# A change to a kernel

A Trainium2 kernel in raw Bass. Each change is traced through the code before it is run; then its result is given, and at the end why.

## The inputs

From the reference program:

~~~python
D_MODEL = 1024
BATCH = 1
SEQ = 1024
DEPTH = 2
GRID_W = 64
CTX_LEN = 256
D_MIX = D_MODEL
HEAD_DIM = 64
A_WIDTH = D_MIX // 2
A_HEADS = A_WIDTH // HEAD_DIM
A_KV_HEADS = A_HEADS // 4
A_GROUP = A_HEADS // A_KV_HEADS
B_WIDTH = D_MIX // 4
B_GROUPS = B_WIDTH // HEAD_DIM
CHUNK = 128
C_WIDTH = D_MIX // 4
C_HEADS = C_WIDTH // HEAD_DIM
C_QK_DIM = HEAD_DIM // 2
D_FF = 256 * ((8 * D_MODEL // 3 + 255) // 256)
CONV_W = 3
Q_BLOCK = 128
ROPE_THETA = 10000.0
EPS = 1e-6
N_MOD = 6
IN_SIZES = (A_WIDTH, A_KV_HEADS * HEAD_DIM, A_KV_HEADS * HEAD_DIM,
            B_WIDTH, B_WIDTH,
            C_WIDTH, C_WIDTH, C_WIDTH)
IN_SPLITS = tuple(int(s) for s in np.cumsum(IN_SIZES)[:-1])
D_IN = int(sum(IN_SIZES))
kernel_name = "hybrid_headgroup_dit_block"
_drawn_inputs = setup_inputs
def setup_inputs(seed: int = 0) -> dict:
    key = jax.random.key(seed)
    ks = jax.random.split(key, 26)
    nrm = lambda k, shp: jax.random.normal(k, shp, jnp.float32)
    L, D = DEPTH, D_MODEL
    return {
        "x": nrm(ks[0], (BATCH, SEQ, D)),
        "c": nrm(ks[1], (BATCH, D)),
        "ctx": nrm(ks[2], (BATCH, CTX_LEN, D)),
        "c_ctx": nrm(ks[3], (D,)),
        "w_mod": nrm(ks[4], (L, D, N_MOD * D)) * (0.5 * D ** -0.5),
        "b_mod": nrm(ks[5], (L, N_MOD * D)) * 0.01,
        "g_pre_mix": 1.0 + 0.02 * nrm(ks[6], (L, D)),
        "g_post_mix": 1.0 + 0.02 * nrm(ks[7], (L, D)),
        "w_in": nrm(ks[8], (L, D, D_IN)) * D ** -0.5,
        "gq_a": 1.0 + 0.02 * nrm(ks[9], (L, HEAD_DIM)),
        "gk_a": 1.0 + 0.02 * nrm(ks[10], (L, HEAD_DIM)),
        "gv_b": 1.0 + 0.02 * nrm(ks[11], (L, B_WIDTH)),
        "w_s": nrm(ks[12], (L, B_GROUPS, CHUNK, CHUNK)) * CHUNK ** -0.5,
        "b_s": nrm(ks[13], (L, B_GROUPS, CHUNK)) * 0.02,
        "lam_q1": nrm(ks[14], (L, C_QK_DIM)) * 0.1,
        "lam_k1": nrm(ks[15], (L, C_QK_DIM)) * 0.1,
        "lam_q2": nrm(ks[16], (L, C_QK_DIM)) * 0.1,
        "lam_k2": nrm(ks[17], (L, C_QK_DIM)) * 0.1,
        "g_sub_c": 1.0 + 0.02 * nrm(ks[18], (L, HEAD_DIM)),
        "w_out": nrm(ks[19], (L, D_MIX, D)) * D_MIX ** -0.5,
        "g_pre_ffn": 1.0 + 0.02 * nrm(ks[20], (L, D)),
        "g_post_ffn": 1.0 + 0.02 * nrm(ks[21], (L, D)),
        "w_up": nrm(ks[22], (L, D, 2 * D_FF)) * D ** -0.5,
        "w_conv": nrm(ks[23], (L, CONV_W, 2 * D_FF)) * CONV_W ** -0.5,
        "b_conv": nrm(ks[24], (L, 2 * D_FF)) * 0.02,
        "w_down": nrm(ks[25], (L, D_FF, D)) * D_FF ** -0.5,
    }
def setup_inputs(seed=0):
    import zlib
    import numpy as np
    out = dict(_drawn_inputs(seed))
    spreads = {}
    factors = {'g_pre_mix': 6.336,
     'g_post_mix': 6.464,
     'gq_a': 8.0,
     'gk_a': 8.0,
     'gv_b': 8.0,
     'b_s': 8.0,
     'lam_q1': 8.0,
     'lam_k1': 6.3,
     'lam_q2': 5.409,
     'lam_k2': 3.505,
     'g_sub_c': 55.915,
     'g_pre_ffn': 5.271,
     'g_post_ffn': 7.007,
     'b_conv': 5.467}
    for name, (base, spread) in spreads.items():
        noise = np.random.default_rng([zlib.crc32(name.encode()), seed]).standard_normal(out[name].shape)
        drawn = base * np.exp(spread * noise) if base else spread * noise
        out[name] = __import__('jax').numpy.asarray(drawn.astype(out[name].dtype))
    for name, factor in factors.items():
        out[name] = (out[name] * factor).astype(out[name].dtype)
    return out
~~~

## The kernel

This version passes the check below. Parts that the changes do not touch are left out, as marked.

~~~python
from contextlib import ExitStack
import numpy as np
import concourse.bass as bass
from concourse import mybir
F32 = mybir.dt.float32
F32R = mybir.dt.float32r
ALU = mybir.AluOpType
ACT = mybir.ActivationFunctionType
AX = mybir.AxisListType.X
P = 128
DEPTH = 2
D = 1024
SEQ = 1024
CTX_LEN = 256
GRID_W = 64
HD = 64
AH = 8
# ... lines 18 to 20 left out
CH = 4
CD = HD // 2
DFF = 2816
D_IN = 2048
N_MOD = 6
EPS = 1e-6
ROPE_THETA = 10000.0
KD = D // P
CT = CTX_LEN // P
NT = (CTX_LEN + SEQ) // P
# ... lines 31 to 33 left out
SHIFT_MIX, SCALE_MIX, GATE_MIX, SHIFT_FFN, SCALE_FFN, GATE_FFN = range(N_MOD)
LAM_INIT = [0.8 - 0.6 * float(np.exp(-0.3 * l)) for l in range(DEPTH)]
KV_COLS = [(1536, 2048, 0), (512, 768, 512)]
KV_N = 768
# ... lines 38 to 52 left out
QW_AT = 49056
QW_END = 143360
Y_AT = 151456
# ... lines 56 to 61 left out
    for width, at in ((HD, 0), (CD, HD)):
# ... lines 63 to 71 left out
def skewed(e, n, stages, ahead):
    last = max(lag for lag, _ in stages)
    assert ahead % 2 == 0 and n % 2 == 0 and ahead >= last
    for s in range(ahead):
        for lag, stage in stages:
# ... lines 77 to 83 left out
        for lag, stage in stages:
# ... lines 85 to 94 left out
class Phase:
    def __init__(self, nc, name):
        self.nc, self.name, self.ctx, self.sems = nc, name, ExitStack(), []
# ... lines 98 to 104 left out
    def sb(self, name, shape, dt=F32):
        return self.ctx.enter_context(self.nc.sbuf_tensor(f"{self.name}_{name}", shape, dt))
# ... lines 107 to 112 left out
    def within(self, arena):
        at, end = arena[0], arena[0] + arena[1]
        def place(name, shape, dt=F32):
            nonlocal at
            tile = self.nc.alloc_sbuf_tensor_at(f"{self.name}_{name}", shape, dt, offset=at)
            at += 4 * int(np.prod(shape[1:]))
            assert at <= end
            return tile
        return place
    def ps(self, name, shape, dt=F32):
        return self.ctx.enter_context(self.nc.psum_tensor(f"{self.name}_{name}", shape, dt))
# ... lines 124 to 129 stand in the diff
        self.dram, self.cols, self.n = dram.rearrange("(k p) c -> k p c", p=P), cols, n
        self.raw = ph.sb("w_raw", [P, self.RING, n])
        self.hi, self.lo = ph.sb("w_hi", [P, KD, n], F32R), ph.sb("w_lo", [P, KD, n], F32R)
        self.loaded = [ph.sem(f"w_loaded{i}") for i in range(self.RING)]
        self.hi_done, self.lo_done = ph.sem("w_hi_done"), ph.sem("w_lo_done")
    def sync(self, e):
        for k in range(KD):
            slot = k % self.RING
            if k >= self.RING:
                e.wait_ge(self.lo_done, k - self.RING + 1)
            for a, b, at in self.cols:
                e.dma_start(self.raw[:, slot, at:at + b - a], self.dram[k, :, a:b]).then_inc(self.loaded[slot], 16)
    def scalar(self, e):
        for k in range(KD):
            slot = k % self.RING
            e.wait_ge(self.loaded[slot], 16 * len(self.cols) * (k // self.RING + 1))
            e.copy(self.hi[:, k, :], self.raw[:, slot, :]).then_inc(self.hi_done, 1)
    def vector(self, e):
        for k in range(KD):
            e.wait_ge(self.hi_done, k + 1)
            e.tensor_tensor(self.lo[:, k, :], self.raw[:, k % self.RING, :], self.hi[:, k, :], ALU.subtract).then_inc(self.lo_done, 1)
    def ready(self, e, k):
        e.wait_ge(self.lo_done, k + 1)
class NormTurn:
    def __init__(self, ph, c, which, hT_d, t0):
        self.c, self.which, self.hT_d, self.t0 = c, which, hT_d, t0
        self.xn = ph.sb("xn", [P, 2, D])
        self.ss, self.ms, self.rs = (ph.sb(f"nt_{n}", [P, 2]) for n in ("ss", "ms", "rs"))
        self.tp = ph.ps("hT_turn", [P, KD, P])
        self.hf = ph.sb("hf", [P, 2, KD, P])
        self.hs = ph.sb("hs", [P, 2, 2, KD, P], F32R)
        self.ss_done, self.ms_done, self.rs_done = (ph.sem(f"nt_{n}") for n in ("ss_done", "ms_done", "rs_done"))
        self.xn_done = ph.sem("nt_xn_done")
        self.turned = ph.sem("nt_turned")
        self.mod_done = ph.sem("nt_mod_done")
        self.hi_done = ph.sem("nt_hi_done")
        self.lo_done = ph.sem("nt_lo_done")
        self.stored = [ph.sem("hT_stored0"), ph.sem("hT_stored1")]
# ... lines 168 to 218 left out
class Setup:
    def __init__(self, ph, l, c, inp, bank=None):
        self.l, self.c, self.inp = l, c, inp
# ... lines 222 to 229 left out
        for at, src in ((V_GMIX, inp["g_pre_mix"][l].rearrange("(r f) -> r f", f=P)),
                        (V_GFFN, inp["g_pre_ffn"][l].rearrange("(r f) -> r f", f=P)),
                        (V_TAP, inp["w_conv"][l].rearrange("w (r f) -> (w r) f", f=P)),
                        (V_BCONV, inp["b_conv"][l].rearrange("(r f) -> r f", f=P)),
                        (V_BS, inp["b_s"][l])):
# ... lines 235 to 244 left out
        l, c, inp = self.l, self.c, self.inp
        e.wait_ge(self.zeroed, 1)
        for at, n, src in self.pieces:
# ... lines 248 to 285 left out
class Modulation:
# ... lines 287 to 289 left out
    def __init__(self, ph, cs, inp, mod_d, groups, ring, accs, one_bank=False):
        self.one_bank = one_bank
        self.cs, self.mod_d, self.groups, self.ring, self.accs = cs, mod_d, groups, ring, accs
        self.sel, self.bias = ph.sb("m_sel", [P, 24, 32]), ph.sb("m_bias", [P, self.CW])
        self.zeroed, self.bias_in, self.sel_done = (ph.sem(f"m_{m}") for m in ("zeroed", "bias_in", "sel_done"))
        self.b_v = inp["b_mod"].rearrange("l (r c) -> (l r) c", c=self.CW)
        self.wm = ph.sb("m_wm", [P, ring, self.GRP, self.CW])
        self.rows = ph.sb("m_rows", [P, 2, self.CW])
        self.acc = ph.ps("m_acc", [P, accs, self.CW])
        self.turn = self.acc[:, 0, :].rearrange("p (b f) -> p b f", f=P) if one_bank else ph.ps("m_turn", [P, 4, P])[:, :, :]
        self.w_in = [ph.sem(f"m_w_in{i}") for i in range(ring)]
        self.w_used, self.rows_done, self.turned, self.ab_done = (ph.sem(f"m_{m}") for m in ("w_used", "rows_done", "turned", "ab_done"))
        self.stored = {gi: ph.sem(f"m_stored{gi}") for gi, (_, g) in enumerate(groups) if any(kind == "gate" for kind, _, _ in self.USES[g])}
        self.w_v = inp["w_mod"].rearrange("l (k p) (g j c) -> l g k p j c", p=P, g=self.NG, j=self.GRP)
        self.chunks = KD * len(groups)
        self.abs = [sum(2 for kind, _, _ in self.USES[g] if kind != "gate") for _, g in groups]
# ... lines 306 to 450 left out
class QueryLoads:
    HEAD = 4
    def __init__(self, nc, ph, l, c, x_of, w_in, tiles):
        self.c, self.x_of, self.tiles, self.w_v = c, x_of, tiles, w_in.rearrange("(k p) c -> p k c", p=P)
        place = QW_AT
        def at(name, shape, dt=F32, keep=False):
            nonlocal place
            tile = nc.alloc_sbuf_tensor_at(f"qw{l}_{name}", shape, dt, offset=place)
            if not keep:
                place += -(-4 * int(np.prod(shape[1:])) // 32) * 32
            assert place <= QW_END
            return tile
        self.x = at("x", [P, 2, D])
        self.ss, self.ms, self.rs = (at(f"n_{m}", [P, 2]) for m in ("ss", "ms", "rs"))
        self.w_raw = at("w_raw", [P, KD, Q_N], keep=True)
        self.w_lo, self.w_hi = at("w_lo", [P, KD, Q_N], F32R), at("w_hi", [P, KD, Q_N], F32R)
        self.sqj = at("sqj", [P, D])
        self.x_stored = ph.sem(f"qw{l}_x_stored")
        self.x_in, self.w_loaded = [ph.sem(f"qw{l}_x_in{i}") for i in range(2)], [ph.sem(f"qw{l}_w_loaded{i}") for i in range(KD // 2)]
        self.w_hi_done, self.w_lo_done = ph.sem(f"qw{l}_w_hi_done"), ph.sem(f"qw{l}_w_lo_done")
        self.ss_done, self.stat_done, self.xn_done = ph.sem(f"qw{l}_ss_done"), ph.sem(f"qw{l}_stat_done"), ph.sem(f"qw{l}_xn_done")
# ... lines 472 to 474 left out
        for a, b, at in Q_COLS:
# ... lines 476 to 496 left out
    def split_lo(self, e, k):
        e.wait_ge(self.w_hi_done, k + 1)
        e.tensor_tensor(self.w_lo[:, k, :], self.w_raw[:, k, :], self.w_hi[:, k, :], ALU.subtract).then_inc(self.w_lo_done, 1)
def front_phase(nc, l, c, ql, hT_d, q_d, y_d, rope_in, tiles, n_queries, ahead, kl):
    N, NQ = len(tiles), n_queries
    with Phase(nc, f"fr{l}") as ph:
# ... lines 503 to 506 left out
        raw = ph.sb("raw", [P, 2, AH * HD + 2 * CH * CD])
# ... lines 508 to 517 left out
        hp = ph.ps("hT_turn", [P, KD, P])
# ... lines 519 to 521 left out
        h_turned, mod_done, hi_done, lo_done = (ph.sem(m) for m in ("h_turned", "mod_done", "hi_done", "lo_done"))
# ... lines 523 to 582 left out
        def _(e):
            def hi(i, h):
# ... lines 585 to 759 left out
        def _(e):
# ... lines 761 to 768 left out
            def lo(i, h):
                u, ks = i % 2, slice(4 * h, 4 * h + 4)
# ... lines 771 to 863 left out
class KeyLoads:
    def __init__(self, nc, ph, w_in, hT_d, order):
        self.w_raw, self.w_lo = ph.pair("w_raw", "w_lo", [P, KD, KV_N])
        self.w_hi = nc.alloc_sbuf_tensor_at(f"{ph.name}_w_hi", [P, KD, KV_N], F32R, offset=KVW_AT)
        self.hs = nc.alloc_sbuf_tensor_at(f"{ph.name}_hs", [P, 2, 2, KD, P], F32R, offset=KVH_AT)
        self.w_v, self.hT_d, self.order = w_in.rearrange("(k p) c -> p k c", p=P), hT_d, order
        self.loaded, self.h_in = ph.sem("kvw_loaded"), [ph.sem("h_in0"), ph.sem("h_in1")]
        self.w_hi_done, self.w_lo_done = ph.sem("w_hi_done"), ph.sem("w_lo_done")
    def first(self, e):
        for a, b, at in KV_COLS:
# ... lines 874 to 879 left out
    def split_lo(self, e, k):
        e.wait_ge(self.w_hi_done, k + 1)
        e.tensor_tensor(self.w_lo[:, k, :], self.w_raw[:, k, :], self.w_hi[:, k, :], ALU.subtract).then_inc(self.w_lo_done, 1)
def kv_phase(nc, l, c, kl, hT_d, rope_in, fq, mod_of, setup_of, gk_in):
    N = NT
# ... lines 885 to 892 left out
    with Phase(nc, f"kv{l}") as ph:
# ... lines 894 to 896 left out
        ph.sb("place", [P, (KVH_END - ph.next_place()) // 4])
        assert ph.next_place() == KVH_END
        kv = ph.ps("kv", [P, 2, 1024])
        raw = ph.sb("raw", [P, 2, KV_N])
# ... lines 901 to 911 left out
        mm_done = ph.sem("mm_done")
# ... lines 913 to 1045 left out
        def _(e):
            def post_k(r):
# ... lines 1048 to 1075 left out
                e.tensor_tensor(stC[:, :, 1], kcr[:, u].unsqueeze(2).broadcast_to(wide), stC[:, :, 0], ALU.subtract).then_inc(post, 1)
# ... lines 1077 to 1091 left out
class FirstQueries:
    def __init__(self, nc, ph, l, stage, q_d, block):
        self.c_at = ph.next_place()
        self.quA = nc.alloc_sbuf_tensor_at(f"al{l}_quA", [P, 2, 8, P], F32R, offset=stage[0])
        self.quC = nc.alloc_sbuf_tensor_at(f"al{l}_quC", [P, 2, 8, P], F32R, offset=self.c_at)
        self.q_d, self.block = q_d, block
        self.qA_in, self.qC_in = [ph.sem(f"qA_in{i}") for i in range(2)], [ph.sem(f"qC_in{i}") for i in range(2)]
    def load_a(self, e, u):
# ... lines 1100 to 1106 stand in the diff
    HEAD = [0, 1, 4, 5, 2, 3, 6, 7]
    END = NS + 10
    HEADK, MID, MAIN_C = 1024, 256, 1536
    assert NK == HEADK + MID and MAIN_C == NK + MID
    WHOLE = {0: (0, 3), 1: (3, 6), 2: (6, NT)}
# ... lines 1112 to 1126 left out
        at, done = {}, 0
# ... lines 1128 to 1138 left out
    for n in range(END):
# ... lines 1140 to 1144 left out
        turns += [("TA", n - 1, 2)] if 0 <= n - 1 < NS and 2 in groups_a(n - 1) else []
        turns += [("TC", key_c(n), 2)] if key_c(n) is not None and 2 in groups_c(key_c(n)) else []
        turns += [("OC", unit_at(n, O_C), 0)] if unit_at(n, O_C) is not None else []
# ... lines 1148 to 1155 stand in the diff
        quA, quC, qA_in, qC_in = fq.quA, fq.quC, fq.qA_in, fq.qC_in
        yA, yC = st("yA", [P, 2, AH * HD]), st("yC", [P, 2, 4, HD])
        oTA, oTC = st("oTA", [P, 2, P]), st("oTC", [P, P])
        oc, sq = st("oc", [P, 4, HD]), st("sq", [P, 4, HD])
        prA, prC = ph.sb("prA", [P, 4, NK]), ph.sb("prC", [P, 3, NK])
# ... lines 1161 to 1169 left out
        maxA, maxC = ph.sem("maxA"), ph.sem("maxC")
# ... lines 1171 to 1239 left out
        def _(e):
# ... lines 1241 to 1326 left out
            for n in range(END):
# ... lines 1328 to 1358 left out
                    turn_a(n - 1, 2)
                if 2 in by_c:
# ... lines 1361 to 1366 stand in the diff
                e.wait_ge(sA_done, n + 1)
                if n >= 4:
                    e.wait_ge(tA_done, turnsA[n - 4])
                w = keys_of(n) * P
                e.tensor_scalar(prA[:, n % 4, 0:w], S[:, 0:w], -1.0, None, ALU.mult, ALU.min, nmA[:, n % 4:n % 4 + 1]).then_inc(maxA, 1)
            def max_c(n):
# ... lines 1373 to 1380 left out
                e.tensor_scalar(dst, S[:, at:at + w], -1.0, None, ALU.mult, ALU.min, nmC[:, n % 6:n % 6 + 1]).then_inc(maxC, 1)
# ... lines 1382 to 1442 left out
            for n in range(END):
# ... lines 1444 to 1462 left out
                if n < NS:
                    max_c(n)
                if unit_at(n, O_C) is not None:
                    finish_c(unit_at(n, O_C))
                if 0 <= n - 1 < NS:
# ... lines 1468 to 1474 stand in the diff
            def combine(k):
                unit, j, w = k // 2 % 4, k % 2, keys_of(2 * k) * P
# ... lines 1477 to 1497 left out
            for n in range(END):
                if octet_at(n, 15) is not None:
# ... lines 1500 to 1505 stand in the diff
                u = n // 4
                e.wait_ge(maxA, n + 1)
# ... lines 1508 to 1512 left out
            def exp_c(n):
                k, sub, u = n // 2, n % 2, n // 4
                e.wait_ge(maxC, n + 1)
# ... lines 1516 to 1522 left out
            def pa_out(n, g):
# ... lines 1524 to 1528 left out
                e.copy(ptA[:, ka:kb, pair % 3, n % 2, :], bank("TA", n, g)[:, 0:kb - ka, :]).then_inc(outA_act, 1)
            def pc_out(k):
# ... lines 1531 to 1535 left out
                e.copy(ptC[:, ka:kb, u % 2, k % 2, :], bank("TC", k, 0)[:, 0:kb - ka, :]).then_inc(outC_act, 1)
            def oT_a(u):
# ... lines 1538 to 1540 left out
                e.copy(oTA[:, :, :], bank("PVA", u, 0)[:, 0:2]).then_inc(oTA_done, 1)
            def oT_c(u):
# ... lines 1543 to 1545 left out
                e.copy(oTC[:, :], bank("PVC", u, 0)[:, 0]).then_inc(oTC_done, 1)
            for n in range(END):
# ... lines 1548 to 1555 left out
                if unit_at(n, PV_C) is not None:
                    oT_c(unit_at(n, PV_C))
                if n < NS:
# ... lines 1559 to 1565 stand in the diff
        self.y = nc.alloc_sbuf_tensor_at(f"wo{l}_y", [P, 2, D], F32, offset=Y_AT)
        self.y_in = [ph.sem(f"wo{l}_y_in{u}") for u in range(2)]
        self.raw = nc.alloc_sbuf_tensor_at(f"wo{l}_w_raw", [P, KD, D], F32, offset=WO_AT)
        self.lo = nc.alloc_sbuf_tensor_at(f"wo{l}_w_lo", [P, KD, D], F32R, offset=WO_AT)
        self.hi = nc.alloc_sbuf_tensor_at(f"wo{l}_w_hi", [P, KD, D], F32R, offset=WO_AT + 4 * KD * D)
# ... lines 1571 to 1576 stand in the diff
        for i in range(KD // 2):
            e.dma_start(self.raw[:, 2 * i:2 * i + 2, :], self.w_v[:, 2 * i:2 * i + 2, :]).then_inc(self.loaded[i], 16)
    def split_hi(self, e, k):
        e.wait_ge(self.loaded[k // 2], 16)
        e.copy(self.hi[:, k, :], self.raw[:, k, :]).then_inc(self.hi_done, 1)
# ... lines 1582 to 1592 stand in the diff
        self.raw = nc.alloc_sbuf_tensor_at(f"up{l}_u_raw", [P, 2, KD, P], F32, offset=U_AT)
        self.hi = nc.alloc_sbuf_tensor_at(f"up{l}_u_hi", [P, 2, KD, P], F32R, offset=U_AT + 8 * KD * P)
        self.lo = nc.alloc_sbuf_tensor_at(f"up{l}_u_lo", [P, 2, KD, P], F32R, offset=U_AT + 16 * KD * P)
        self.loaded, self.hi_done = [ph.sem(f"up{l}_in{s}") for s in range(2)], ph.sem(f"up{l}_hi_done")
        self.up_v = inp["w_up"][l].rearrange("(k p) (s c) -> p k s c", p=P, s=2)
    def first(self, e):
        for s in range(2):
            e.dma_start(self.raw[:, s], self.up_v[:, :, s, 0:P]).then_inc(self.loaded[s], 16)
    def split_hi(self, e, s):
        e.wait_ge(self.loaded[s], 16)
        e.copy(self.hi[:, s], self.raw[:, s]).then_inc(self.hi_done, 1)
    def split_lo(self, e, s):
        e.wait_ge(self.hi_done, s + 1)
        e.tensor_tensor(self.lo[:, s], self.raw[:, s], self.hi[:, s], ALU.subtract)
def gates(ph, inp, mod_d, l, which_gate, g_name, G, g):
# ... lines 1608 to 1613 left out
    def vector(e):
        e.wait_ge(g_in, 48)
        for v in range(2):
# ... lines 1617 to 1623 stand in the diff
        w_hi, w_lo = wo.hi, wo.lo
        hf = ph.sb("hf", [P, KD, P])
        G = ph.sb("G", [P, 2, D])
        gates_sync, gates_vector = gates(ph, inp, mod_d, l, GATE_MIX, "g_post_mix", G, hf[:, :, :].rearrange("p k f -> p (k f)"))
        x, xn = ph.sb("x", [P, 2, D]), ph.sb("xn", [P, 2, D])
        ys = ph.sb("ys", [P, 2, 2, KD, P], F32R)
# ... lines 1630 to 1636 stand in the diff
        y_turned, ys_hi, ys_lo, mm_done = (ph.sem(m) for m in ("y_turned", "ys_hi", "ys_lo", "mm_done"))
        sqo_done, sto_done, tn_done, sum_done = (ph.sem(m) for m in ("sqo_done", "sto_done", "tn_done", "sum_done"))
        sqx_done, stx_done, xn_done = (ph.sem(m) for m in ("sqx_done", "stx_done", "xn_done"))
        diff_done, x_hi, x_lo = ph.sem("diff_done"), ph.sem("x_hi"), ph.sem("x_lo")
        h_turned, mod_done, hi_done, lo_done = (ph.sem(m) for m in ("h_turned", "mod_done", "hi_done", "lo_done"))
# ... lines 1642 to 1645 left out
        def _(e):
            def load_y(i):
                if i >= 2:
                    e.wait_ge(y_turned, 2 * (i - 2) + 2)
                e.dma_start(y[:, i % 2, :], y_d[i + t0]).then_inc(y_in[i % 2], 16)
            def load_x(i):
# ... lines 1652 to 1654 left out
                e.dma_start(x[:, i % 2, :], x_of(i + t0)).then_inc(x_in[i % 2], 16)
            def store(i):
                e.wait_ge(sum_done, i + 1)
                e.dma_start(xs_d[i + t0], x[:, i % 2, :]).then_inc(x_stored[i % 2], 16)
# ... lines 1659 to 1680 left out
        def _(e):
            def y_hi(i, h):
                e.wait_ge(y_turned, 2 * i + h + 1)
                if i >= 2 and h == 0:
                    e.wait_ge(mm_done, i - 1)
                e.copy(ys[:, i % 2, 0, 4 * h:4 * h + 4, :], yT[:, 4 * h:4 * h + 4, :]).then_inc(ys_hi, 1)
            def square_o(i):
                u = i % 2
                e.wait_ge(mm_done, i + 1)
                if i >= 2:
                    e.wait_ge(h_turned, 2 * (i - 2) + 2)
                e.activation(xn[:, u, :], op[:, u, :], ACT.Square, scale=D ** -0.5, accum_out=sso[:, u:u + 1]).then_inc(sqo_done, 1)
            def square_x(i):
                u = i % 2
                e.wait_ge(sum_done, i + 1)
                e.activation(xn[:, u, :], x[:, u, :], ACT.Square, scale=D ** -0.5, accum_out=ssx[:, u:u + 1]).then_inc(sqx_done, 1)
# ... lines 1697 to 1701 left out
            def hi(i, h):
                e.wait_ge(mod_done, KD * i + 4 * h + 4)
                e.copy(hT[:, 0, 4 * h:4 * h + 4, i * P:(i + 1) * P], hf[:, 4 * h:4 * h + 4, :]).then_inc(hi_done, 1)
            def first_hi(i, h):
                e.wait_ge(mod_done, KD * i + 4 * h + 4)
                e.copy(hv.hi[1 + h][:, :, i * P:(i + 1) * P], hv.raw[:, 4 * h:4 * h + 4, i * P:(i + 1) * P]).then_inc(x_hi, 1)
            def second_hi(i):
# ... lines 1709 to 1716 stand in the diff
                if i + 1 < N:
                    y_hi(i + 1, 0)
                if 0 <= i - 1 < N:
                    square_x(i - 1)
                if 0 <= i - LAG < N and hv is None:
# ... lines 1722 to 1768 left out
        def _(e):
            def turn_y(i, h):
                if h == 0:
                    e.wait_ge(y_in[i % 2], 16 * (i // 2) + 16)
                if i:
                    e.wait_ge(ys_lo, 2 * (i - 1) + h + 1)
                for k in range(4 * h, 4 * h + 4):
                    ins = e.transpose(yT[:, k, :], y[:, i % 2, k * P:(k + 1) * P], c.ident[:, :])
                ins.then_inc(y_turned, 1)
# ... lines 1778 to 1785 left out
            def project(i, q):
                u, a = i % 2, 512 * (q // 2)
                if q == 0 and i >= 2:
                    e.wait_ge(tn_done, i - 1)
# ... lines 1790 to 1804 stand in the diff
                    if q % 2 == 0 and i + 1 < N:
                        turn_y(i + 1, q // 2)
                    if q % 2 == 1 and 0 <= i - LAG < N:
                        turn_h(i - LAG, q // 2)
        @block.vector
        def _(e):
            def y_lo(i, h):
                ks = slice(4 * h, 4 * h + 4)
                e.wait_ge(ys_hi, 2 * i + h + 1)
                e.tensor_tensor(ys[:, i % 2, 1, ks, :], yT[:, ks, :], ys[:, i % 2, 0, ks, :], ALU.subtract).then_inc(ys_lo, 1)
# ... lines 1815 to 1822 left out
            def modulate(i, h):
                v = stream(i)
                e.wait_ge(h_turned, 2 * i + h + 1)
                if i and hv is None:
                    e.wait_ge(lo_done, 2 * (i - 1) + h + 1)
# ... lines 1828 to 1830 left out
            def lo(i, h):
                ks, at = slice(4 * h, 4 * h + 4), slice(i * P, (i + 1) * P)
                e.wait_ge(hi_done, 2 * i + h + 1)
                e.tensor_tensor(hT[:, 1, ks, at], hf[:, ks, :], hT[:, 0, ks, at], ALU.subtract).then_inc(lo_done, 1)
            def first_lo(i, h):
                at = slice(i * P, (i + 1) * P)
                e.wait_ge(x_hi, 2 * i + h + 1)
                e.tensor_tensor(hv.lo[1 + h][:, :, at], hv.raw[:, 4 * h:4 * h + 4, at], hv.hi[1 + h][:, :, at],
                                ALU.subtract).then_inc(x_lo, 1)
            def second_lo(i):
# ... lines 1841 to 1851 stand in the diff
                    y_lo(i + 1, 0)
                for h in range(2):
                    if h and i + 1 < N:
                        y_lo(i + 1, 1)
                    if 0 <= i - LAG < N:
# ... lines 1857 to 1859 left out
                        if hv is None:
                            lo(i - LAG, h)
                        elif i - LAG < HALF:
                            first_lo(i - LAG, h)
                        elif i - LAG > HALF and h == 0:
# ... lines 1865 to 1871 stand in the diff
    CHUNKS = [(a, min(a + 512, TOKS)) for a in range(0, TOKS, 512)]
    UNITS = 2 * n
# ... lines 1874 to 1878 left out
    with Phase(nc, f"ff{l}") as ph:
# ... lines 1880 to 1885 left out
        assert ph.next_place() == U_AT
        u_raw, u_hi, u_lo = up_first.raw, up_first.hi, up_first.lo
        ph.sb("u_place", [P, 3, 2, KD, P])
        ss, ms, rs = (ph.sb(m, [P, n]) for m in ("ss", "ms", "rs"))
# ... lines 1890 to 1898 stand in the diff
        u_in, d_in = [ph.sem("u_in_gate"), ph.sem("u_in_value")], ph.sem("d_in")
        u_hi_done, d_hi_done = ph.sem("u_hi_done"), ph.sem("d_hi_done")
# ... lines 1901 to 1968 left out
        def _(e):
            e.sem_inc(up_done, 2)
            e.sem_inc(dn_done, UNITS)
            def up(j):
# ... lines 1973 to 2165 left out
class Halves:
    K = KD // 2
    T = SEQ // 2
    def __init__(self, nc, ph, outer, l, inp):
        K, T = self.K, self.T
        at = outer.next_place()
        self.raw = outer.sb("raw", [P, KD, SEQ])
        self.acc = nc.alloc_sbuf_tensor_at(f"{outer.name}_acc", [P, SEQ // P, D], F32, offset=at)
        self.hi, self.lo, self.sum = [None] * 7, [None] * 7, [None] * 7
# ... lines 2175 to 2181 left out
        hi = [at_u(f"hi{i}", 6 + i, F32R) for i in range(4)]
        lo = [at_u(f"lo{i}", 10 + i, F32R) for i in range(3)]
# ... lines 2184 to 2192 left out
        self.hi[n] = ph.sb(f"x{n}_hi", [P, self.K, self.T], F32R)
# ... lines 2194 to 2204 left out
    def sum_first(self, e, j, later=True):
# ... lines 2206 to 2209 left out
        e.tensor_tensor(self.first[:, :, :], self.w1g[:, :, :], self.w1v[:, :, :], ALU.subtract).then_inc(self.u_sum, 1)
# ... lines 2211 to 2213 left out
    def sum_mixed(self, e, j, later=True):
# ... lines 2215 to 2217 left out
        e.tensor_tensor(self.mixed[:, :, :], self.both[:, :, :], self.w1g[:, :, :], ALU.subtract).then_inc(self.u_sum, 1)
    def sum_last(self, e, j):
        e.wait_ge(self.in2g, j * 16 + 16)
        e.wait_ge(self.u_lo_done, j * 7 + 4)
        e.tensor_tensor(self.mixed[:, :, :], self.w2g[:, :, :], self.mixed[:, :, :], ALU.subtract).then_inc(self.u_sum, 1)
    def split_hi(self, e, j, n, later=True):
# ... lines 2224 to 2236 left out
            e.wait_ge(self.u_sum, j * 4 + 2)
        e.copy(self.u_hi[n][:, :, :], self.u_of[n][:, :, :]).then_inc(self.u_hi_done, 1)
# ... lines 2239 to 2245 stand in the diff
    AFTER_LAST = {2: (0, 4), 3: (4, 8), 4: (8, 12), 5: (12, 16), 6: (16, 16)}
    REGIONS = [(0, T - 1), (T - 1, SEQ)]
    FIRST = T // P - 1
    with Phase(nc, f"ff{l}") as ph:
        for n in range(3, 7):
            hv.operand(ph, n)
        assert ph.next_place() == UH_AT
        ph.sb("u_place", [P, 13, K, P])
        tz = [ph.sb("t_gate", [P, SEQ]), ph.sb("t_value", [P, SEQ])]
# ... lines 2255 to 2264 stand in the diff
        G = nc.alloc_sbuf_tensor_at(f"ff{l}_G", [P, D], F32, offset=free + 4 * D * N)
        g = nc.alloc_sbuf_tensor_at(f"ff{l}_g", [P, D], F32, offset=free + 4 * D * (N + 1))
        x_in, g_in, g_done = [ph.sem(f"x_in{t}") for t in range(N)], ph.sem("gate_in"), ph.sem("gate_done")
        x_sum, x_hi, x_lo = ([ph.sem(f"x{n}_{m}") for n in range(3, 7)] for m in ("summed", "hi_done", "lo_done"))
# ... lines 2269 to 2357 left out
        def _(e):
            def up(j, n, out, more=False):
# ... lines 2360 to 2671 left out
def hybrid_block_kernel(nc, inp, out, probe=None):
    mod_d = nc.dram_tensor("mod_d", (DEPTH, 2, N_MOD * D), F32, kind="Internal").ap()
    xs_d = nc.dram_tensor("xs_d", (NT, P, D), F32, kind="Internal").ap()
    hT_d = nc.dram_tensor("hT_d", (NT, P, 2, KD, P), F32, kind="Internal").ap()
    q_d = nc.dram_tensor("q_d", (NT // 2, 4, P, 8, P), F32, kind="Internal").ap()
    y_d = nc.dram_tensor("y_d", (NT, P, D), F32, kind="Internal").ap()
    x_v = inp["x"].rearrange("b (t p) d -> (b t) p d", p=P)
    ctx_v = inp["ctx"].rearrange("b (t p) d -> (b t) p d", p=P)
    out_v = out.rearrange("b (t p) d -> (b t) p d", p=P)
    with Phase(nc, "c") as ph:
        loads = ph
        shared = Consts()
        shared.ident = ph.sb("ident", [P, P])
# ... lines 2685 to 2697 left out
        for l, c in enumerate(cs):
            last = l == DEPTH - 1
            t0 = CT if last else 0
            x_of = (lambda t: xs_d[t]) if l else first_layer_tile(ctx_v, x_v)
            tiles = list(range(t0, NT)) + list(range(t0))
            with Phase(nc, f"st{l}") as outer:
                stage = (outer.next_place(), 4 * KD * KV_N)
                kl = KeyLoads(nc, outer, inp["w_in"][l], hT_d, tiles)
                with Phase(nc, f"qw{l}") as weights:
                    assert weights.next_place() == QW_AT
                    weights.sb("place", [P, (QW_END - QW_AT) // 4])
                    if l == 0:
                        ql = QueryLoads(nc, loads, l, c, x_of, inp["w_in"][l], tiles)
                        pre_phase(nc, cs, inp, mod_d, ql)
                    front_phase(nc, l, c, ql, hT_d, q_d, y_d, inp["rope"], tiles, NT - t0, l == 0, kl)
                with Phase(nc, f"keys{l}") as keys:
                    at = keys.within((KEYS_AT, 4 * (4 * TOK + 2 * CH * TOK + NT * (AKV + CH) * HD)))
                    c.kA, c.kC = at("kA", [P, 4, TOK], F32R), at("kC", [P, 2 * CH, TOK], F32R)
                    c.v = at("v", [P, NT, AKV + CH, HD])
                    wo = OutLoads(nc, loads, l, inp, y_d, t0)
                    b0 = t0 // 2
                    fq = FirstQueries(nc, keys, l, stage, q_d, b0)
                    kv_phase(nc, l, c, kl, hT_d, inp["rope"], fq,
# ... lines 2721 to 2738 stand in the diff
    import concourse.bacc as _bacc
    from concourse.bass_utils import run_bass_kernel_spmd as _run
    nc = _bacc.Bacc("TRN2", target_bir_lowering=False, num_devices=1)
    arrays, inp = {}, {}
    host = {name: np.ascontiguousarray(inputs[name]) for name in _INS}
    host["ident"], host["rope"] = np.eye(P, dtype=np.float32), rope_tables()
    for name, a in host.items():
        arrays[f"in_{name}_dram"] = a
        inp[name] = nc.dram_tensor(f"in_{name}_dram", a.shape, mybir.dt.from_np(a.dtype), kind="ExternalInput").ap()
# ... lines 2748 to 2751 left out
~~~

## The check

Each version is built for the chip and then run in the instruction-level simulator with its race detector on. The run must end, and the outputs must be finite and agree with the reference within bounds. A version can fail by a data race, a semaphore race, a deadlock, NaN or inf, wrong values, a read of memory that it has not written, or a refusal by the build. The simulator fills memory that was never written with NaN and refuses most reads of bytes that still belong to an earlier tile.

## Change 1, to the kernel above

~~~diff
--- before.py
+++ after.py
@@ -124,6 +124,23 @@
     def sem(self, name):
         self.sems.append(self.nc.alloc_semaphore(f"{self.name}_{name}"))
         return self.sems[-1]
+class Banks:
+    def __init__(self, nc, name):
+        self.ctx = ExitStack()
+        self.all = self.ctx.enter_context(nc.psum_tensor(name, [P, 4096], F32))
+    def views(self):
+        at = 0
+        def place(*shape):
+            nonlocal at
+            n = int(np.prod(shape))
+            assert at % 512 == 0 and at + n <= 4096
+            view, at = self.all[:, at:at + n], at + n
+            if len(shape) == 2:
+                view = view.rearrange("p (a b) -> p a b", b=shape[1])
+            if len(shape) == 3:
+                view = view.rearrange("p (a b c) -> p a b c", b=shape[1], c=shape[2])
+            return view
+        return place
 class SplitLoad:
     RING = 4
     def __init__(self, ph, dram, cols, n):
@@ -1100,7 +1117,7 @@
         e.dma_start(self.quA[:, u].bitcast(F32), self.q_d[self.block, u]).then_inc(self.qA_in[u], 16)
     def load_c(self, e, u):
         e.dma_start(self.quC[:, u].bitcast(F32), self.q_d[self.block, 2 + u]).then_inc(self.qC_in[u], 16)
-def attention_phase(nc, l, c, b0, KEYS, q_d, y_d, stage, fq, ahead):
+def attention_phase(nc, l, c, b0, KEYS, q_d, y_d, stage, fq, ahead, banks):
     blocks, NK = len(KEYS), TOK
     STEPS, UNIT = 16, 8
     NS, NC, NU = STEPS * blocks, STEPS * blocks // 2, STEPS * blocks // 4
@@ -1148,8 +1165,9 @@
     turn_of = {what: at for at, what in enumerate(turns)}
     BANKS = 3
     with Phase(nc, f"al{l}") as ph:
-        S = ph.ps("S", [P, 2 * NK])
-        ring = ph.ps("ring", [P, BANKS, 4, P])
+        at_bank = banks.views()
+        S, ring = at_bank(2 * NK), at_bank(BANKS, 4, P)
+        yT, op = S[:, 0:D].rearrange("p (k f) -> p k f", f=P), S[:, D:2 * D]
         st = ph.within(stage)
         assert ph.next_place() == fq.c_at
         st("first_quA", [P, 2, 8, P]), ph.sb("first_quC", [P, 2, 8, P])
@@ -1361,6 +1379,12 @@
                     turn_c(k, 2)
                 if unit_at(n, O_C) is not None:
                     out_c(unit_at(n, O_C))
+                if n == NS + 2:
+                    e.wait_ge(maxA, NS)
+                    e.wait_ge(maxC, NS)
+                    ahead.turn_first(e, yT, c.ident)
+            ahead.project_hi(e, op)
+            ahead.project_lo(e, op, 0)
         @block.vector
         def _(e):
             def max_a(n):
@@ -1468,7 +1492,7 @@
                     pa_out(n - 1)
                 if k is not None and 2 in groups_c(k):
                     pc_out(k, 2)
-                ahead.vector_tail(e, n - NS)
+                ahead.vector_tail(e, n - NS, yT)
         @block.gpsimd
         def _(e):
             PC = 4
@@ -1500,6 +1524,7 @@
                     stats(octet_at(n, 15))
                 if n % 2 == 1 and n // 2 < NC:
                     combine(n // 2)
+            ahead.last_lo(e)
         @block.scalar
         def _(e):
             def exp_a(n):
@@ -1559,7 +1584,7 @@
                     for g in A_ACT:
                         if g in groups_a(n):
                             pa_out(n, g)
-                ahead.scalar_tail(e, n - NS)
+                ahead.scalar_tail(e, n - NS, yT)
 class OutLoads:
     def __init__(self, nc, ph, l, inp, y_d, t0):
         self.y_d, self.t0 = y_d, t0
@@ -1571,6 +1596,43 @@
         self.loaded = [ph.sem(f"wo{l}_in{i}") for i in range(KD // 2)]
         self.hi_done, self.lo_done = ph.sem(f"wo{l}_hi_done"), ph.sem(f"wo{l}_lo_done")
         self.w_v = inp["w_out"][l].rearrange("(k p) c -> p k c", p=P)
+        self.ys = nc.alloc_sbuf_tensor_at(f"wo{l}_ys", [P, 2, KD, P], F32R, offset=Y_AT - 16 * KD * P)
+        self.y_turned, self.ys_hi, self.ys_lo = (ph.sem(f"wo{l}_{m}") for m in ("y_turned", "ys_hi", "ys_lo"))
+        self.last_lo_done = ph.sem(f"wo{l}_last_lo_done")
+    def turn_first(self, e, yT, ident):
+        e.wait_ge(self.y_in[0], 16)
+        for k in range(KD):
+            ins = e.transpose(yT[:, k, :], self.y[:, 0, k * P:(k + 1) * P], ident[:, :])
+            if k % 4 == 3:
+                ins.then_inc(self.y_turned, 1)
+    def first_hi(self, e, yT):
+        for h in range(2):
+            e.wait_ge(self.y_turned, h + 1)
+            e.copy(self.ys[:, 0, 4 * h:4 * h + 4, :], yT[:, 4 * h:4 * h + 4, :]).then_inc(self.ys_hi, 1)
+    def first_lo(self, e, yT):
+        for h in range(2):
+            ks = slice(4 * h, 4 * h + 4)
+            e.wait_ge(self.ys_hi, h + 1)
+            e.tensor_tensor(self.ys[:, 1, ks, :], yT[:, ks, :], self.ys[:, 0, ks, :], ALU.subtract).then_inc(self.ys_lo, 1)
+    def last_lo(self, e):
+        e.wait_ge(self.hi_done, KD)
+        e.tensor_tensor(self.lo[:, KD - 1, :], self.raw[:, KD - 1, :], self.hi[:, KD - 1, :], ALU.subtract).then_inc(self.last_lo_done, 1)
+    def project_hi(self, e, op):
+        for a in (0, 512):
+            for k in range(KD):
+                if a == 0:
+                    e.wait_ge(self.hi_done, k + 1)
+                    e.wait_ge(self.ys_lo, k // 4 + 1)
+                e.matmul(op[:, a:a + 512], self.ys[:, 1, k, :], self.hi[:, k, a:a + 512], start=k == 0, stop=False, skip_group_check=True)
+                e.matmul(op[:, a:a + 512], self.ys[:, 0, k, :], self.hi[:, k, a:a + 512], start=False, stop=False, skip_group_check=True)
+    def project_lo(self, e, op, a):
+        for k in range(KD):
+            if a == 0 and k < KD - 1:
+                e.wait_ge(self.lo_done, k + 1)
+            elif a == 0:
+                e.wait_ge(self.last_lo_done, 1)
+            ins = e.matmul(op[:, a:a + 512], self.ys[:, 0, k, :], self.lo[:, k, a:a + 512], start=False, stop=k == KD - 1, skip_group_check=True)
+        return ins
     def first(self, e):
         for u in range(2):
             e.dma_start(self.y[:, u, :], self.y_d[self.t0 + u]).then_inc(self.y_in[u], 16)
@@ -1582,11 +1644,15 @@
     def split_lo(self, e, k):
         e.wait_ge(self.hi_done, k + 1)
         e.tensor_tensor(self.lo[:, k, :], self.raw[:, k, :], self.hi[:, k, :], ALU.subtract).then_inc(self.lo_done, 1)
-    def scalar_tail(self, e, n):
+    def scalar_tail(self, e, n, yT):
+        if n == 3:
+            self.first_hi(e, yT)
         for k in {2: range(2), 3: range(2, KD)}.get(n, ()):
             self.split_hi(e, k)
-    def vector_tail(self, e, n):
-        for k in {3: range(2), 4: range(2, 3), 7: range(3, 5), 9: range(5, KD - 1)}.get(n, ()):
+    def vector_tail(self, e, n, yT):
+        if n == 4:
+            self.first_lo(e, yT)
+        for k in {3: range(2), 7: range(2, 4), 9: range(4, KD - 1)}.get(n, ()):
             self.split_lo(e, k)
 class UpLoads:
     def __init__(self, nc, ph, l, inp):
@@ -1617,7 +1683,7 @@
             e.tensor_tensor(G[:, v, :], G[:, v, :], g[:, :], ALU.mult).then_inc(g_done, 1)
         e.wait_ge(g_done, 2)
     return sync, vector
-def mix_out_phase(nc, l, c, t0, inp, mod_d, y_d, x_of, xs_d, hT, wo, up, hv=None):
+def mix_out_phase(nc, l, c, t0, inp, mod_d, y_d, x_of, xs_d, hT, wo, up, banks, hv=None):
     N, LAG = NT - t0, 2
     HALF = N // 2
     with Phase(nc, f"mo{l}") as ph:
@@ -1630,7 +1696,8 @@
         assert ph.next_place() == Y_AT
         ph.sb("y_place", [P, 2, D])
         y, y_in = wo.y, wo.y_in
-        yT, op, hp = ph.ps("yT", [P, KD, P]), ph.ps("op", [P, 2, D]), ph.ps("hT_turn", [P, KD, P])
+        at_bank = banks.views()
+        yT, op, hp = at_bank(KD, P), at_bank(2, D), at_bank(KD, P)
         sso, mso, rso, ssx, msx, rsx = (ph.sb(m, [P, 2]) for m in ("sso", "mso", "rso", "ssx", "msx", "rsx"))
         x_in, x_stored = ([ph.sem(f"{m}{u}") for u in range(2)] for m in ("x_in", "x_stored"))
         assert ph.next_place() <= WO_AT
@@ -1709,8 +1776,7 @@
                 at = slice((i - HALF) * P, (i - HALF + 1) * P)
                 e.wait_ge(diff_done, i - HALF + 1)
                 e.copy(hv.hi[0][:, :, at], hv.sum[0][:, :, at]).then_inc(x_hi, 1)
-            for h in range(2):
-                y_hi(0, h)
+            e.sem_inc(ys_hi, 2)
             for i in range(N + LAG):
                 if 0 <= i - 1 < N:
                     square_o(i - 1)
@@ -1790,15 +1856,15 @@
                 if q < 2:
                     e.wait_ge(ys_lo, 2 * i + q + 1)
                 for k in range(4 * (q % 2), 4 * (q % 2) + 4):
-                    if i == 0 and q < 2:
-                        e.wait_ge(wo.lo_done, k + 1)
                     ins = product(e, op[:, u, a:a + 512], (ys[:, u, 0, k, :], ys[:, u, 1, k, :]),
                                   (w_hi[:, k, a:a + 512], w_lo[:, k, a:a + 512]), k == 0, k == KD - 1)
                 if q == 3:
                     ins.then_inc(mm_done, 1)
+            e.sem_inc(y_turned, 2)
             for h in range(2):
-                turn_y(0, h)
-            for i in range(N + LAG):
+                turn_y(1, h)
+            wo.project_lo(e, op[:, 0, :], 512).then_inc(mm_done, 1)
+            for i in range(1, N + LAG):
                 for q in range(4):
                     if i < N:
                         project(i, q)
@@ -1841,11 +1907,10 @@
                 at = slice((i - HALF) * P, (i - HALF + 1) * P)
                 e.wait_ge(x_hi, 2 * HALF + i - HALF + 1)
                 e.tensor_tensor(hv.lo[0][:, :, at], hv.sum[0][:, :, at], hv.hi[0][:, :, at], ALU.subtract).then_inc(x_lo, 1)
-            for h in range(2):
-                y_lo(0, h)
-            wo.split_lo(e, KD - 1)
-            gates_vector(e)
+            e.sem_inc(ys_lo, 2)
             for i in range(N + LAG):
+                if i == 1:
+                    gates_vector(e)
                 if 0 <= i - 1 < N:
                     residual(i - 1)
                 if i + 1 < N:
@@ -1865,7 +1930,7 @@
                             second_lo(i - LAG - 1)
             if hv is not None:
                 second_lo(N - 1)
-def ffn_phase(nc, l, c, t0, inp, mod_d, hT, up_first, xs_d, out_of, nxt):
+def ffn_phase(nc, l, c, t0, inp, mod_d, hT, up_first, xs_d, out_of, nxt, banks):
     n = NT - t0
     TOKS = n * P
     SEGS = [(0, CTX_LEN), (CTX_LEN, TOKS)] if t0 == 0 else [(0, TOKS)]
@@ -1890,9 +1955,10 @@
         x_in = [ph.sem("x_in0"), ph.sem("x_in1")]
         sq_done, pow_done, scaled, added = (ph.sem(m) for m in ("sq_done", "pow_done", "scaled", "added"))
         d_hi, d_lo = ph.sb("d_hi", [P, 2, D], F32R), ph.sb("d_lo", [P, 2, D], F32R)
-        z = [ph.ps("z_gate", [P, 1536]), ph.ps("z_value", [P, 1536])]
+        at_bank = banks.views()
+        z = [at_bank(1536), at_bank(1536)]
         a_hi, a_lo = ph.sb("a_hi", [P, 2, TOKS], F32R), ph.sb("a_lo", [P, 2, TOKS], F32R)
-        dn = ph.ps("dn", [P, 2, 512])
+        dn = at_bank(2, 512)
         x = [ph.sb("x", [P, D])[:, :], tz[1][:, 0:D]]
         G = u_raw[:, :, :, :].rearrange("p s k c -> p s (k c)")
         gates_sync, gates_vector = gates(ph, inp, mod_d, l, GATE_FFN, "g_post_ffn", G, d_raw[:, :])
@@ -2239,7 +2305,7 @@
     def split_lo(self, e, j, n):
         e.wait_ge(self.u_hi_done, j * 7 + (n + 1))
         e.tensor_tensor(self.u_lo[n][:, :, :], self.u_of[n][:, :, :], self.u_hi[n][:, :, :], ALU.subtract).then_inc(self.u_lo_done, 1)
-def ffn_halves_phase(nc, l, c, inp, mod_d, hv, xs_d, out_of):
+def ffn_halves_phase(nc, l, c, inp, mod_d, hv, xs_d, out_of, banks):
     N, T, K, LAST = SEQ // P, SEQ // 2, KD // 2, NF - 1
     M = 2 * N
     AFTER = {2: (0, 3), 3: (3, 6), 4: (6, 9), 5: (9, 12), 6: (12, 14)}
@@ -2255,10 +2321,11 @@
         a_hi, a_lo = ph.sb("a_hi", [P, SEQ], F32R), ph.sb("a_lo", [P, SEQ], F32R)
         d_raw, d_hi, d_lo = ph.sb("d_raw", [P, D]), ph.sb("d_hi", [P, D], F32R), ph.sb("d_lo", [P, D], F32R)
         ss, ms, rs = (ph.sb(m, [P, N]) for m in ("ss", "ms", "rs"))
-        zg, zv, ze = ph.ps("z_gate", [P, SEQ]), ph.ps("z_value", [P, SEQ]), ph.ps("z_extra", [P, T])
+        at_bank = banks.views()
+        zg, zv, ze = at_bank(SEQ), at_bank(SEQ), at_bank(T)
         z = [zg, zv]
         one, value, extra = tz[0][:, 0:T], tz[0][:, T:SEQ], tz[1][:, T:SEQ]
-        dn = ph.ps("dn", [P, 3, 512])
+        dn = at_bank(3, 512)
         acc, raw = hv.acc, hv.raw
         free = hv.free
         x = [nc.alloc_sbuf_tensor_at(f"ff{l}_x{t}", [P, D], F32, offset=free + 4 * D * t) for t in range(N)]
@@ -2721,18 +2788,21 @@
                              lambda ph: Modulation(ph, cs, inp, mod_d, [(l, 1), (l, 2)] + ([] if last else [(1, 0)]), 2, 1, True),
                              None if last else lambda ph, mod: Setup(ph, 1, cs[1], inp, mod.turn),
                              inp["gk_a"][l] if last else None)
-                    attention_phase(nc, l, c, b0, ([] if last else [CT]) + [NT] * ((NT - CT) // 2), q_d, y_d, stage, fq, wo)
+                    banks = Banks(nc, f"banks{l}")
+                    attention_phase(nc, l, c, b0, ([] if last else [CT]) + [NT] * ((NT - CT) // 2), q_d, y_d, stage, fq, wo, banks)
             with Phase(nc, f"h{l}") as outer:
                 if last:
                     hv = Halves(nc, loads, outer, l, inp)
-                    mix_out_phase(nc, l, c, t0, inp, mod_d, y_d, x_of, xs_d, None, wo, None, hv)
-                    ffn_halves_phase(nc, l, c, inp, mod_d, hv, xs_d, lambda t: out_v[t - CT])
+                    mix_out_phase(nc, l, c, t0, inp, mod_d, y_d, x_of, xs_d, None, wo, None, banks, hv)
+                    ffn_halves_phase(nc, l, c, inp, mod_d, hv, xs_d, lambda t: out_v[t - CT], banks)
+                    banks.ctx.close()
                     continue
                 up = UpLoads(nc, loads, l, inp)
                 hT = outer.sb("hT", [P, 2, KD, (NT - t0) * P], F32R)
-                mix_out_phase(nc, l, c, t0, inp, mod_d, y_d, x_of, xs_d, hT, wo, up)
+                mix_out_phase(nc, l, c, t0, inp, mod_d, y_d, x_of, xs_d, hT, wo, up, banks)
                 ql = QueryLoads(nc, loads, l + 1, cs[l + 1], lambda t: xs_d[t], inp["w_in"][l + 1], list(range(CT, NT)) + list(range(CT)))
-                ffn_phase(nc, l, c, t0, inp, mod_d, hT, up, xs_d, lambda t: xs_d[t], ql)
+                ffn_phase(nc, l, c, t0, inp, mod_d, hT, up, xs_d, lambda t: xs_d[t], ql, banks)
+                banks.ctx.close()
 _INS = ["x", "c", "ctx", "c_ctx", "w_mod", "b_mod", "g_pre_mix", "g_post_mix", "w_in", "gq_a", "gk_a", "gv_b", "w_s", "b_s",
         "lam_q1", "lam_k1", "lam_q2", "lam_k2", "g_sub_c", "w_out", "g_pre_ffn", "g_post_ffn", "w_up", "w_conv", "b_conv", "w_down"]
 def kernel(**inputs):
~~~

### Trace

1. The diff, hunk by hunk.
 - `Banks`: one PSUM tensor [P, 4096] (16 KiB, 8 banks) and `views()`.
 - `attention_phase`: `S` (2560 words) and `ring` (1536 words) become views; `yT` = words 0:1024 of S, `op` = 1024:2048.
 - Attention PE: `turn_first` at n = NS+2, then `project_hi` and `project_lo(…, 0)` after the loop.
 - Attention vector and scalar tails take `yT`; gpsimd gains `last_lo`.
 - `OutLoads`: new `ys` at `Y_AT - 16*KD*P`, four semaphores, the tile-0 helpers; lo-split schedule changed.
 - `mix_out_phase`: PSUM views; tile 0's turn, hi, lo and most of its projection removed; `sem_inc` stand-ins for `y_turned`, `ys_hi`, `ys_lo`; `gates_vector` moved to i == 1; PE loop starts at 1.
 - Both FFN phases: PSUM views.
 - Driver: `Banks` opened before attention, closed at the end of each layer.

2. PSUM geometry. Attention: S takes banks 0-4, ring 5-7, total 4096 words. Mix: yT 0-1, op 2-5, hp 6-7. Attention's `op` is words 1024:2048, exactly mix `op[:, 0, :]`, banks 2-3. FFN: 1536+1536+1024 = 4096. Halves: 1024+1024+512+1536 = 4096. Every start is a multiple of 512, so `assert at % 512 == 0` holds. `banks` opens after `kv_phase` returns and closes before the next layer, so its 8 banks do not compete with another phase's.

3. Does `turn_first` overwrite scores still being read? The printed S readers are `max_a` and `max_c`, one increment each per n < NS. PE waits `maxA >= NS` and `maxC >= NS` before the first transpose. Turns and PV results are read through `bank(...)`, whose definition is left out; `BANKS = 3` and the old allocation point to ring. `op` in banks 2-3 is written later on the same PE queue, behind those waits.

4. Bank sharing during the turn. k = 0..3 fills bank 0 and increments `y_turned` to 1; k = 4..7 fills bank 1 and makes it 2. `first_hi` h=0 reads bank 0 after 1, while PE writes bank 1. `first_lo` h waits `ys_hi >= h+1`, so vector touches bank 0 only after scalar's copy of it completed; scalar is then in bank 1. TensorE matmuls complete in order, so an increment on k = 3 covers k = 0..2.

5. Can the tail deadlock? PE at NS+2 needs the maxima and `y_in[0]`. `first` issues both y loads before the weights, and scalar at NS+2 already needs `loaded[0]`. The call site of `first` is left out, so whether it depends on a later PE action is not visible. Scalar NS+3 waits `y_turned`, from PE NS+2. Vector NS+4 waits `ys_hi`, from scalar NS+3. PE waits for `ys_lo` only after its loop. `hi_done` reaches 8 at scalar NS+3; vector's split range ends at k = 6 at NS+9; gpsimd's `last_lo` waits `hi_done >= 8`. No cycle in the printed lines.

6. Weight splits. Vector: {0,1}, {2,3}, {4,5,6}, in increasing order, so `lo_done` reaches 7. `project_lo` waits k+1 for k < 7 and `last_lo_done` for k = 7. `last_lo` has SBUF operands only, which GpSimd may access. It writes slice 7 over raw slice 7, whose other reader, `split_hi`, finished at `hi_done` = 8.

7. Where is the new `ys`? Y_AT - 16384 = 135072, length 8192, ending 143264. In mix, `ys` is 16384 bytes ending at Y_AT, so the new tile coincides with its slot 0. But does the range hold live attention data? Stage starts at 49056 - 24576 = 24480; attention's stack starts at 49056: quC 8192, prA 20480, prC 15360, reaching 93088. By their indexing ptA needs about 10·3·2·128·4 = 30720 and ptC about 20480, reaching at least 144288. The new tile therefore probably lies in a transposed-probability buffer; the allocations themselves are left out.

8. Is that buffer dead when `first_hi` writes? The keys occupy 76800 bytes above about 144288, so v (after 61440) starts at 205728 or higher. WO_AT is at least 159648, and `wo.hi` spans at least 192416 to 225184. On this layout, hi slices k >= 2 reach into v's range, which PV matmuls read. The passing code writes slices 2..7 at scalar NS+3, after that trip's `oT_c`, and slices 0,1 at NS+2. That is consistent with all PV work being complete there. `first_hi` sits in the same tail behind the same `oT_c`, so the ptA/ptC readers would be finished too. This rests on inferred addresses and remains the weak point.

9. Arithmetic of tile 0. Each half starts with `start=k == 0` on ylo·hi, then adds yhi·hi; `project_lo` adds yhi·lo. Half 0 finishes in attention. Half 512 finishes in mix with `start=False`; between them `turn_y(1)` writes banks 0-1 only. The Trainium skill's PSUM page confines the start clear to the output's own bank, so banks 2-3 keep their bits and sums. All three products appear once per half.

10. Mix counts. `y_turned` starts at 2, and turn_y(1) makes it 3 and 4; y_hi(1,h) wants 3 and 4. `ys_hi` starts at 2; y_lo(1,h) wants 3 and 4. `ys_lo` starts at 2; turn_y(1,h) wants 1 and 2, project(1,q) wants 3 and 4. `mm_done` is 1 after the deferred half; square_o(0) wants 1. y_hi(2,0) wants `mm_done >= 1`, protecting ys slot 0 from the deferred reads. Last tile N-1: PE trip N-2 turns it, trip N-1 projects it, and `mm_done` is N.

11. Loads. load_y(2) wants `y_turned >= 2`, met by the inserted increment. Its old reader, `turn_first`, finished before scalar's waited `y_turned` in the previous block, and y slot 0 has no tile-0 reader in mix. turn_y(2) waits `y_in[0] >= 32`.

12. Removed waits: PE's `wo.lo_done` per k. Attention's `project_lo` waited for all seven and the last slice before PE reached mix, so project(1) finds w_lo complete. `gates_vector` at i == 1 precedes residual(0), the first G use in the printed order, and hf is first needed by modulate at i = LAG = 2. At i = 0 vector does only y_lo(1,0) and y_lo(1,1).

13. Weighing. No printed line yields a fault. The riskiest new access is `first_hi` writing `self.ys` at 135072 inside attention; what appears to close it is its position after `oT_c(unit_at(n, PV_C))` in scalar's NS+3 trip. The next risk, S reuse, closes with `e.wait_ge(maxC, NS)` and its twin. The hidden layout leaves some chance of a race. The forecast is that the version will pass.

Verdict before the run: it passes the check (chance of passing: 80 in 100).

### Result

The version passed the check. It also gave the right result on a Trainium2 chip.

## Why change 1 passed

A near version read memory that it had not written, or went out of bounds:

~~~text
RuntimeError: Attempt to read data for psum tensor mo0_op (id: 13) accessed memory that's potentially conflicting with
  - al0_S (line 123, 
~~~

From that version to this one (the hunks that bear on the fault; 6 others are left out):

~~~diff
--- before.py
+++ after.py
@@ -125,4 +125,21 @@
         self.sems.append(self.nc.alloc_semaphore(f"{self.name}_{name}"))
         return self.sems[-1]
+class Banks:
+    def __init__(self, nc, name):
+        self.ctx = ExitStack()
+        self.all = self.ctx.enter_context(nc.psum_tensor(name, [P, 4096], F32))
+    def views(self):
+        at = 0
+        def place(*shape):
+            nonlocal at
+            n = int(np.prod(shape))
+            assert at % 512 == 0 and at + n <= 4096
+            view, at = self.all[:, at:at + n], at + n
+            if len(shape) == 2:
+                view = view.rearrange("p (a b) -> p a b", b=shape[1])
+            if len(shape) == 3:
+                view = view.rearrange("p (a b c) -> p a b c", b=shape[1], c=shape[2])
+            return view
+        return place
 class SplitLoad:
     RING = 4
@@ -1149,6 +1166,6 @@
     BANKS = 3
     with Phase(nc, f"al{l}") as ph:
-        S = ph.ps("S", [P, 2 * NK])
-        ring = ph.ps("ring", [P, BANKS, 4, P])
+        at_bank = banks.views()
+        S, ring = at_bank(2 * NK), at_bank(BANKS, 4, P)
         yT, op = S[:, 0:D].rearrange("p (k f) -> p k f", f=P), S[:, D:2 * D]
         st = ph.within(stage)
@@ -1680,5 +1697,6 @@
         ph.sb("y_place", [P, 2, D])
         y, y_in = wo.y, wo.y_in
-        yT, op, hp = ph.ps("yT", [P, KD, P]), ph.ps("op", [P, 2, D]), ph.ps("hT_turn", [P, KD, P])
+        at_bank = banks.views()
+        yT, op, hp = at_bank(KD, P), at_bank(2, D), at_bank(KD, P)
         sso, mso, rso, ssx, msx, rsx = (ph.sb(m, [P, 2]) for m in ("sso", "mso", "rso", "ssx", "msx", "rsx"))
         x_in, x_stored = ([ph.sem(f"{m}{u}") for u in range(2)] for m in ("x_in", "x_stored"))
@@ -2769,16 +2789,19 @@
                              None if last else lambda ph, mod: Setup(ph, 1, cs[1], inp, mod.turn),
                              inp["gk_a"][l] if last else None)
-                    attention_phase(nc, l, c, b0, ([] if last else [CT]) + [NT] * ((NT - CT) // 2), q_d, y_d, stage, fq, wo)
+                    banks = Banks(nc, f"banks{l}")
+                    attention_phase(nc, l, c, b0, ([] if last else [CT]) + [NT] * ((NT - CT) // 2), q_d, y_d, stage, fq, wo, banks)
             with Phase(nc, f"h{l}") as outer:
                 if last:
                     hv = Halves(nc, loads, outer, l, inp)
-                    mix_out_phase(nc, l, c, t0, inp, mod_d, y_d, x_of, xs_d, None, wo, None, hv)
-                    ffn_halves_phase(nc, l, c, inp, mod_d, hv, xs_d, lambda t: out_v[t - CT])
+                    mix_out_phase(nc, l, c, t0, inp, mod_d, y_d, x_of, xs_d, None, wo, None, banks, hv)
+                    ffn_halves_phase(nc, l, c, inp, mod_d, hv, xs_d, lambda t: out_v[t - CT], banks)
+                    banks.ctx.close()
                     continue
                 up = UpLoads(nc, loads, l, inp)
                 hT = outer.sb("hT", [P, 2, KD, (NT - t0) * P], F32R)
-                mix_out_phase(nc, l, c, t0, inp, mod_d, y_d, x_of, xs_d, hT, wo, up)
+                mix_out_phase(nc, l, c, t0, inp, mod_d, y_d, x_of, xs_d, hT, wo, up, banks)
                 ql = QueryLoads(nc, loads, l + 1, cs[l + 1], lambda t: xs_d[t], inp["w_in"][l + 1], list(range(CT, NT)) + list(range(CT)))
-                ffn_phase(nc, l, c, t0, inp, mod_d, hT, up, xs_d, lambda t: xs_d[t], ql)
+                ffn_phase(nc, l, c, t0, inp, mod_d, hT, up, xs_d, lambda t: xs_d[t], ql, banks)
+                banks.ctx.close()
 _INS = ["x", "c", "ctx", "c_ctx", "w_mod", "b_mod", "g_pre_mix", "g_post_mix", "w_in", "gq_a", "gk_a", "gv_b", "w_s", "b_s",
         "lam_q1", "lam_k1", "lam_q2", "lam_k2", "g_sub_c", "w_out", "g_pre_ffn", "g_post_ffn", "w_up", "w_conv", "b_conv", "w_down"]
~~~

The easiest place to break is the sum carried across two phases. Attention puts tile 0's hi products in `op = S[:, D:2 * D]`. Mix then runs `wo.project_lo(e, op[:, 0, :], 512)` with `start=False`, and `square_o(0)` reads both halves.

The near version had the same helpers, but took attention's `S` and mix's `op` from separate `ph.ps` allocations. Its error names exactly that pair: a read of `mo0_op` conflicting with `al0_S`. The first such read is likely the accumulating matmul, since PE issues it before anything reads `op`. The rule comes from the message and the check's text: the simulator refuses most reads of bytes that another tensor still owns.

Here `self.all` is one tensor, opened before attention and closed after the layer's FFN. Both views cover words 1024:2048, so the name and the bytes stay the same. The separate tensors likely also occupied the same physical banks, as the message suggests. On a chip the near version might therefore have added correctly (not run).

The sum itself survives. `turn_y(1, h)` writes banks 0 and 1, while the skill page on PSUM limits a start clear to the output's own bank. Scores are not overwritten early, because `e.wait_ge(maxA, NS)` and `e.wait_ge(maxC, NS)` precede `turn_first`.

The trace in hindsight. Steps 2, 3, 9 and 10 carried the forecast: equal banks, finished score reads, kept sums, matching counts. Step 2 compared bytes and scope only; no step saw that one shared tensor also settles ownership, which the near run shows to be decisive.

Step 7 is sound as arithmetic, but step 8 is false in "hi slices k >= 2 reach into v's range". With its own figures slice 2 spans 200608 to 204704, below 205728; slice 3 is the first to reach it.

Steps 7 and 8 placed `ptA`, `ptC` and the end of PV work by inference from left-out lines. Step 5 left the call of `first` open. The pass settles these doubts for the simulator; the chip run adds only a right result.

To carry over. When a change carries a PSUM partial sum from one phase into the next, check that both phases address it through one tensor that stays allocated, besides checking that banks, start flags and waits agree.
